# A change to a kernel

A Trainium2 kernel in Tile. Each change is traced through the code before it is run; then its result is given, and at the end why.

## The inputs

From the reference program:

~~~python
D_MODEL = 1024
BATCH = 1
SEQ = 128
DEPTH = 1
DEC_BATCH = 1
DEC_SEQ = 1024
PAST_LEN = 128
GRID_W = 64
MIX_WIDTH = D_MODEL
ATT_WIDTH = MIX_WIDTH // 2
SSM_WIDTH = MIX_WIDTH - ATT_WIDTH
HEAD_DIM = 64
N_ATT_HEADS = ATT_WIDTH // (2 * HEAD_DIM)
SSM_GROUP = 16
N_SSM_GROUPS = SSM_WIDTH // SSM_GROUP
SSM_STATE = 64
IN_WIDTH = 3 * ATT_WIDTH + SSM_WIDTH
D_FF = -(-8 * D_MODEL // (3 * 256)) * 256
N_MOD = 6
Q_BLOCK = 128
ROPE_BASE = 10000.0
NORM_EPS = 1e-6
kernel_name = "hybrid_diffattn_s5_prefix_dit_step"
~~~

The reference program's inputs, by name, type and shape:

~~~text
x_prompt: float32 [1, 128, 1024]
x_sample: float32 [1, 1024, 1024]
cache_k: float32 [1, 1, 128, 8, 64]
cache_v: float32 [1, 1, 128, 4, 128]
state_ssm_re: float32 [1, 1, 2, 32, 64]
state_ssm_im: float32 [1, 1, 2, 32, 64]
c: float32 [1, 1024]
c_ctx: float32 [1024]
w_mod: float32 [1, 1024, 6144]
b_mod: float32 [1, 6144]
norm_g: float32 [1, 4, 1024]
w_in: float32 [1, 1024, 2048]
lam_params: float32 [1, 4, 64]
subln_g: float32 [1, 128]
ssm_lambda_re: float32 [1, 2, 32, 64]
ssm_lambda_im: float32 [1, 2, 32, 64]
ssm_log_step: float32 [1, 2, 32]
ssm_b_re: float32 [1, 2, 32, 64, 16]
ssm_b_im: float32 [1, 2, 32, 64, 16]
ssm_c_re: float32 [1, 2, 32, 16, 64]
ssm_c_im: float32 [1, 2, 32, 16, 64]
ssm_d: float32 [1, 2, 512]
w_glu: float32 [1, 512, 512]
b_glu: float32 [1, 512]
w_o: float32 [1, 1024, 1024]
w_ffn_in: float32 [1, 1024, 5632]
w_ffn_out: float32 [1, 2816, 1024]
~~~

## The kernel

This version passes the check below. Parts that the changes do not touch are left out, as marked.

~~~python
import math
from contextlib import ExitStack
import numpy as np
import concourse.bass as bass
import concourse.tile as tile
from concourse import mybir
from concourse.masks import make_identity
from concourse._compat import with_exitstack
F32 = mybir.dt.float32
F32R = mybir.dt.float32r
BF16 = mybir.dt.bfloat16
I32 = mybir.dt.int32
# ... lines 13 to 16 left out
P = 128
D = 1024
# ... lines 19 to 23 left out
GC = 16
# ... lines 25 to 34 left out
NT = 9
NTOK = NT * P
NQ = NG // 4
NW = 256
EPS = 1e-6
LAM_INIT = 0.8 - 0.6
NKEY = NTOK
KC = 384
NB = 288
# ... lines 44 to 59 left out
):
    nc = tc.nc
    V, A, G, PE, DMA = nc.vector, nc.scalar, nc.gpsimd, nc.tensor, nc.sync
    def pool(name, bufs=1, space=None, side=None):
# ... lines 64 to 86 left out
    q_s = [dr.tile([P, ATT], F32, name=f"q_s{t}") for t in range(NT)]
    k_s = [dr.tile([P, ATT], F32, name=f"k_s{t}") for t in range(NT)]
    v_s = [dr.tile([P, ATT], F32, name=f"v_s{t}") for t in range(NT)]
# ... lines 90 to 94 left out
    o_s = [dr.tile([P, 4, P], F32, name=f"o_s{t}") for t in range(NT)]
    x1_s = [dr.tile([P, D], F32, name=f"x1_s{t}") for t in range(NT)]
# ... lines 97 to 114 left out
        V.tensor_single_scalar(yi, v.bitcast(I32), 1, op=ALU.logical_shift_right)
# ... lines 116 to 128 left out
    def rsqrt1s(pl, cols):
        ts = []
        for ss, scale, tag in cols:
            v, y, f = [pl.tile([P, 1], F32, tag=tag + n, name=tag + n) for n in "vyf"]
            yi = pl.tile([P, 1], I32, tag=tag + "i", name=tag + "i")
            ts.append([v, y, f, yi, yi.bitcast(F32)])
        for (v, y, f, yi, cur), (ss, scale, tag) in zip(ts, cols):
# ... lines 136 to 219 left out
    A.activation(silc[:, :, 0:2].rearrange("p k m -> p m k"), cc, AF.Silu)
# ... lines 221 to 235 left out
    def split_win(c0, kp):
        raw = win_raw.pop((c0, kp))
        pl = p1c if (CHUNKS + [GLU]).index(c0) % 2 else pw1
        wh = pl.tile([P, 2, NW], F32R, tag="wh", bufs=4, name="wh")
        wl = pl.tile([P, 2, NW], F32R, tag="wl", bufs=4, name="wl")
        A.copy(wh, raw)
        V.tensor_sub(wl, raw, wh)
        win_w[c0, kp] = (wh, wl)
# ... lines 244 to 252 left out
    GLU = 2048
# ... lines 254 to 261 left out
    def win_split(n):
        for _ in range(n):
            if wpos["split"] < len(WSEQ):
# ... lines 265 to 268 left out
                later.append(lambda: win_load(max(0, wpos["split"] + 2 - wpos["load"])))
# ... lines 270 to 300 left out
    ss = p0.tile([P, NT], F32, name="ss")
# ... lines 302 to 304 left out
        A.activation(jx, xt[t], AF.Square, accum_out=ss[:, t:t + 1])
# ... lines 306 to 328 left out
    def h_part(gi, k, eng):
# ... lines 330 to 333 left out
        pt = h0p.pop((gi, k))
# ... lines 335 to 338 left out
        elif eng == "V":
# ... lines 340 to 396 left out
    def win_mm(c0, t, tag=None):
        ps = (ps0.tile([P, 512], F32, tag=tag, bufs=1, name="ps_in") if tag else
              ps1.tile([P, 512], F32, tag="mm", bufs=3, name="ps_in"))[:, 0:NW]
        (a, off), (b, _) = hh[t], hl[t]
        for k in range(KD):
            w = win_w[c0, k // 2]
            wh, wl = w[0][:, k % 2, :], w[1][:, k % 2, :]
            la, lb = a[k][:, off:off + P], b[k][:, off:off + P]
            PE.matmul(ps, la, wh, start=(k == 0), stop=False)
            PE.matmul(ps, la, wl, start=False, stop=False)
            PE.matmul(ps, lb, wh, start=False, stop=(k == KD - 1))
            yield ps
    def win_evac(c0, t, ps):
        if c0 >= 1536:
# ... lines 411 to 415 left out
            else:
                st = p1c.tile([P, NW], F32, tag="st", bufs=3, name="st")
                A.copy(st, ps)
                later.append(lambda: DMA.dma_start(u_c[:, cu:cu + NW], st))
# ... lines 420 to 442 left out
        later.append(store)
# ... lines 444 to 453 left out
    def mod_out(j):
        rows = mod_rows(psm0.pop(j))
# ... lines 456 to 459 left out
        for i, n in enumerate(("sh1", "sc1")):
# ... lines 461 to 468 left out
    def step0(mms, ks):
        for k in ks:
            for n, g in enumerate(mms):
# ... lines 472 to 479 left out
    for d, cols in enumerate(((0, NCH), (NCH - 1, NS - 1))):
# ... lines 481 to 522 left out
    A.activation(cs, tr, AF.Sin, scale=0.5)
# ... lines 524 to 572 left out
    r2, rl = th[:, 1, :], tl[:, 1, :]
    V.tensor_scalar(ta, r2, 12288.0, -12288.0, ALU.add, ALU.add)
    V.tensor_sub(tb, r2, ta)
# ... lines 576 to 602 left out
    for b0 in range(0, NQD, 8):
# ... lines 604 to 608 left out
        if b0 == 0:
            for i, o in enumerate((pw[:, 0, 1, :], pw[:, 1, 1, :], fre, fim)):
# ... lines 611 to 651 left out
    for r, src in enumerate((c_re, c_im)):
        DMA.dma_start(craw[:, :, r, :], src[0].rearrange("d g c p -> (d g) c p"))
    for r, src in enumerate((b_re, b_im)):
# ... lines 655 to 680 left out
    def evac0(mms, t):
        win_evac(CHUNKS[0], t, out0.pop(mms))
# ... lines 683 to 782 left out
    def after(f):
        later.append(lambda: later.append(f))
    def build(pb2, Q, d, st):
        def prod(dst, i1, i2, m0, nm):
            s = slice(4 * d, 4 * d + 4)
            v = [prm[:, Q, i, s, None, :].to_broadcast([P, 4, nm, GC]) for i in (i1, i2)]
            a = [apw[:, r, Q, s, m0:m0 + nm][:, :, :, None].to_broadcast([P, 4, nm, GC]) for r in (0, 1)]
            tmp = pb2.tile([P, 4, 9, GC], F32, tag="btmp", bufs=2, name="btmp")
            G.tensor_tensor(tmp[:, :, 0:nm], v[0], a[0], ALU.mult)
            V.tensor_mul(dst, v[1], a[1])
            V.tensor_add(dst, dst, tmp[:, :, 0:nm])
        sm = pb2.tile([P, 4, 8, GC], F32, tag="sm", bufs=2, name="sm")
        prod(sm, 0, 1, d, 8)
        o = pb2.tile([P, 4, 9, GC], F32, tag="out", bufs=5, name="out")
        prod(o, 2, 3, 0, 9)
        after(lambda: DMA.dma_start(mat_s[Q][:, d, 0:576], o.rearrange("p g m c -> p (g m c)")))
        st[d] = (o, sm)
    def build_pe(pb2, Q, d, st):
# ... lines 801 to 825 left out
        later.append(rest)
# ... lines 827 to 834 left out
    def ssm_pipe(sp, Q):
# ... lines 836 to 844 left out
        A.activation(f2, f0, AF.Identity, bias=magic)
# ... lines 846 to 856 left out
        A.activation(f2, f0, AF.Identity, bias=magic)
# ... lines 858 to 865 left out
        r0 = 32 * o
        for g4 in range(4):
            PE.transpose(puc[:, g4 * NCC:(g4 + 1) * NCC],
                         uc[r0:r0 + NCC, gi + g4].rearrange("p i c -> p (i c)"), ident[r0:r0 + NCC, r0:r0 + NCC])
# ... lines 870 to 879 left out
        def tmp(n):
            return sp.tile([P, 2, 2, NS], F32, tag=n, bufs=2, name=n)
        def rotate(x, d, s):
            tA, tB = tmp("tA"), tmp("tB")
# ... lines 884 to 887 left out
        def rot_in(d):
# ... lines 889 to 898 left out
            St = tmp("St")
# ... lines 900 to 911 left out
        def rot_out(d, St):
# ... lines 913 to 935 left out
            Hp.append(H)
# ... lines 937 to 972 left out
        later.append(store)
# ... lines 974 to 979 left out
        if Q % 2 == 1:
            pts = []
            for hf_ in range(2):
# ... lines 983 to 986 left out
                pts.append(pt)
            for hf_ in range(2):
                A.copy(zl_[o][:, hf_ * 512:(hf_ + 1) * 512], pts[hf_])
    def ssm_last(sp):
# ... lines 991 to 1000 left out
        for r, dst in enumerate((new_re, new_im)):
# ... lines 1002 to 1011 left out
    class Pipe:
        def __init__(self, makers, every):
            self.makers, self.every, self.live, self.n = list(makers), every, [], 0
        def step(self):
            if self.makers and self.n in self.every:
                self.live.append(self.makers.pop(0)())
            self.n += 1
            for n, g in enumerate(list(self.live)):
# ... lines 1020 to 1027 left out
    def mod_steps(pl):
# ... lines 1029 to 1035 left out
        for n, (s, k) in enumerate(mseq):
# ... lines 1037 to 1043 left out
            if k == 1:
                if s in (0, 3):
                    br = pl.tile([P, 2, NW], F32, tag="br", bufs=1, name="br")
                    for i, src in enumerate((b_mod[0:1, MSEC[s]:MSEC[s] + D], norm_g[0, 1 + s // 3 * 2:2 + s // 3 * 2, :])):
                        DMA.dma_start(br[:, i, :], bass.AP(tensor=src.tensor, offset=src.offset,
                                                           ap=[[NW, 4], [0, 32], [1, NW]]))
            if k == KD - 1:
# ... lines 1051 to 1053 left out
                if s in (0, 3):
                    def gates(s=s, br=br, rows=rows):
# ... lines 1056 to 1060 left out
                        later.append(store)
                    later.append(gates)
# ... lines 1063 to 1075 left out
    def kv_steps(ktp):
# ... lines 1077 to 1088 left out
        def split(n):
            if n >= len(seq):
                return
            kin = kins.pop(seq[n])
# ... lines 1093 to 1099 left out
        for n, t in enumerate(seq):
            split(n + 1)
            ks = kss.pop(n)
# ... lines 1103 to 1130 left out
    def glu_mm(pl, c, late=0):
        zh, zl = zsp.pop(c)
        n = min(KC, L_LAT - c * KC)
        for m in range(4):
            ps = ps_t("pg") if m >= 4 - late else ps1.tile([P, 512], F32, tag="mm", bufs=3, name="pg")
            for k in range(4):
                wh, wl = win_w[GLU, m // 2 * 2 + k // 2]
                msl = slice(m % 2 * P, m % 2 * P + P)
                PE.matmul(ps[:, :KC], wh[:, k % 2, msl], zh[:, k, :], start=(k == 0), stop=False)
                PE.matmul(ps[:, :KC], wh[:, k % 2, msl], zl[:, k, :], start=False, stop=False)
# ... lines 1141 to 1146 left out
            later.append(lambda g=g, m=m: DMA.dma_start(z2_s[c][:, m, :], g))
            yield
            if m:
                later.pop(0)()
        later.pop(0)()
    def front_side():
# ... lines 1153 to 1167 left out
        while later:
            later.pop(0)()
# ... lines 1170 to 1203 left out
    STEPS = [(c0, t) for c0 in CHUNKS[1:] for t in range(NT)]
    EVERY = (0, 2, 5, 7, 10, 12, 15, 18)
    for s, (c0, t) in enumerate(STEPS):
        ci = 1 + s // NT
# ... lines 1208 to 1234 left out
    def rsqrt_pool(pl, ss, n, scale, tag, bufs=1, split=False):
# ... lines 1236 to 1271 left out
    def q_trans(t, h):
        pt = ps_t("pq").bitcast(F32R)
        for m in range(2):
            for i, s in enumerate((tl_[t]["qh"], tl_[t]["ql"])):
# ... lines 1276 to 1280 left out
    def dims(t):
        return (NT, 3, KC, kvd["l"]) if t < CH else (1, 1, P, kvd["c"])
    def qk(i, m):
# ... lines 1284 to 1299 left out
        u["S"].append(S)
        V.tensor_reduce(u["mx"][:, m:m + 1], S[:, 0:nc3, 0:cw], mybir.AxisListType.XY, ALU.max, negate=True)
    def ex_(i, m):
# ... lines 1303 to 1308 left out
        u["p"].append(p)
# ... lines 1310 to 1330 left out
    def pv(i):
        t, h = units[i]
        nk = dims(t)[0]
        u = us.pop(i)
# ... lines 1335 to 1354 left out
    def o_store(t):
        d = tl_.pop(t)
# ... lines 1357 to 1388 left out
    def wo_mm(t):
        ps = psw.tile([P, 2, 512], F32, tag="mm", bufs=3, name="pso")
        mh, ml = ts_[t]["mh"], ts_[t]["ml"]
        for k in range(KD):
            for i, (l, r) in enumerate(((mh, woh), (mh, wol), (ml, woh))):
# ... lines 1394 to 1407 left out
    vt = vp.tile([P, NT, ATT], F32, name="vt")
# ... lines 1409 to 1453 left out
    for i in range(NH - 2, N):
# ... lines 1455 to 1489 left out
        if j < N:
# ... lines 1491 to 1496 left out
            if tj + 1 < NT:
                q_trans(order[tj + 1], h)
            if h == NH - 1 and tj + 2 < NT:
# ... lines 1500 to 1502 left out
            if h == NH - 1 and tj + 2 < NT:
# ... lines 1504 to 1521 left out
        if i >= NH:
# ... lines 1523 to 1533 left out
            if h == 0 and ti + 2 < NT:
# ... lines 1535 to 1537 left out
    def post_a(n, mid=None, pl=None, x1=None):
        t = order[n]
        d = ts_[t]
        pl = pl or pmx
        st = pl.tile([P, 1], F32, tag="st", bufs=2, name="st")
        d["x1"] = pl.tile([P, D], F32, tag="x1", bufs=2, name="x1") if x1 is None else x1
        A.activation(d["x1"], d["ps"], AF.Square, accum_out=st)
        r = rsqrt1(pl, st, 1.0 / D, "ra")
        if mid:
            mid()
        V.scalar_tensor_tensor(d["x1"], d["ps"], r, gg1[0 if t < CH else 1], ALU.mult, ALU.mult)
        V.tensor_add(d["x1"], d["x1"], d["xr"])
# ... lines 1550 to 1558 left out
    def post_t(n):
        d = ts_[order[n]]
        d["pt"] = []
        for h in range(2):
# ... lines 1563 to 1566 left out
            d["pt"].append(pt)
    def post_c(n):
        if "pt" not in ts_[order[n]]:
            post_t(n)
        d = ts_.pop(order[n])
        mi = 0 if order[n] < CH else 1
        for h in range(2):
            pt = d["pt"][h]
            for j in range(4):
                k = 4 * h + j
                c = n * P
                while c < (n + 1) * P:
                    e = min((n + 1) * P, (c // NB + 1) * NB)
                    q = c // NB
                    dst = quart[q % 2]["A%d%d" % (1 + q // 2, 1 + h)]
                    A.activation(dst[:, j, c - q * NB:e - q * NB], pt[:, j * P + c - n * P:j * P + e - n * P],
                                 AF.Identity, bias=mods["sh2"][:, mi, k:k + 1], scale=mods["sc2"][:, mi, k:k + 1])
                    c = e
# ... lines 1585 to 1589 left out
    o_norm(tp)
    ts_[order[0]]["xr"] = xr0
    post_a(0, None, pa, pa.tile([P, NKEY], F32, tag="p0", bufs=2, name="x1")[:, 0:D])
    second = wo_mm(order[1])
    for _ in range(4):
        next(second)
    o_store(tp)
    post_b(0, pa, pa.tile([P, NKEY], F32, tag="p1", bufs=1, name="xn")[:, 0:D])
    for _ in second:
        pass
    post_t(0)
    mx_split(order[2])
    mx_load(order[3])
    pa_es.close()
    vp_es.close()
    kvd["es"].close()
    rp_es, rp = pool("rp", side="right")
    w0_es, w0 = pool("w0", side="right")
    pm_es, pmx = pool("pmx", side="right")
    slots = {"r": rp}
    def slot(tag, shape=(P, 4, NB), dt=F32R):
        return slots[tag[0]].tile(list(shape), dt, tag=tag, bufs=1, name=tag)
    quart = [{n: slot(f"r{4 * b + i}", dt=F32) for i, n in enumerate(("A11", "A12", "A21", "A22"))} for b in range(2)]
    aop = {}
    def a_split(n, b, src, th, tl, eng=None):
        h, l = slot(th), slot(tl)
        A.copy(h, src)
        (eng or V).tensor_tensor(l, src, h, ALU.subtract)
        aop[n, b] = (h, l)
    SUMS = {"S3": ("A11", "A21", "A11"), "S1": ("A21", "A22", "A21"), "S2": ("A22", "A11", "A22"),
            "S4": ("A12", "A22", "A12")}
    def a_sum(b, which, eng):
        x, y, out = [quart[b][n] for n in SUMS[which]]
        eng.tensor_tensor(out, x, y, ALU.add if which == "S1" else ALU.subtract)
    def s_split(which, b, th, tl, eng=None):
        a_split(which, b, quart[b][SUMS[which][2]], th, tl, eng)
    def xr_load(n):
        xr = pmx.tile([P, D], F32, tag="xr", bufs=1, name="xr")
        DMA.dma_start(xr, x_rows(order[n]))
        ts_[order[n]]["xr"] = xr
    post_c(0)
    gg1[0] = pmx.tile([P, D], F32, tag="gg", bufs=1, name="gg")
    DMA.dma_start(gg1[0], gate_s[0][0:1, :].to_broadcast([P, D]))
    raw, wop = {}, {}
    wlp = {}
    wring = [("w0", i) for i in range(6)]
    wpool = {"w0": w0}
    wslot = {}
    def w_load(f):
        if f >= NF:
            return
        for i, kh in ((0, 0), (1, 0), (1, 1), (0, 1)):
            raw[f, i, kh] = wpool["w0" if f % 2 == 0 else "wl"].tile([P, 4, P], F32, tag=f"raw{f % 2}{i}{kh}", bufs=1,
                                                                    name="raw")
            DMA.dma_start(raw[f, i, kh], wfi[:, 4 * kh:4 * kh + 4, i * DFF + f * P:i * DFF + (f + 1) * P])
    def w_split(f, n, src):
        pl, i = wring.pop(0)
        wslot[f, n] = [(pl, i), 2]
        h, l = [wpool[pl].tile([P, 4, P], F32R, tag=f"w{x}{i}", bufs=1, name=f"w{x}") for x in "hl"]
        A.copy(h, src)
        V.tensor_sub(l, src, h)
        wop[f, n] = (h, l)
    def w_step(f, s, e=None):
        if f >= NF:
            return
        e = e or (G if f < 2 else V)
        r11, r12, r21, r22 = raw[f, 0, 0], raw[f, 1, 0], raw[f, 0, 1], raw[f, 1, 1]
        if s == 0:
            w_split(f, 1, r11)
        elif s == 1:
            e.tensor_tensor(r11, r12, r11, ALU.subtract)
            t2 = wlp["t2"] = w0.tile([P, 4, P], F32, tag="t2", bufs=1, name="t2")
            e.tensor_tensor(t2, r22, r11, ALU.subtract)
            w_split(f, 6, t2)
        elif s == 2:
            w_split(f, 5, r11)
        elif s == 3:
            e.tensor_tensor(r12, r22, r12, ALU.subtract)
            w_split(f, 7, r12)
        elif s == 4:
# ... lines 1670 to 1675 stand in the diff
    wom = {}
    def wo_adv(n):
        m = wom.setdefault(n, [wo_mm(order[n]), 0])
        next(m[0])
        m[1] += 1
        if m[1] == KD:
            next(m[0], None)
    xr_load(1)
    mx_load(order[4])
    post_a(1)
    xr_load(2)
    w_load(0)
    wo_adv(2)
    mx_split(order[3])
    wo_adv(2)
    wo_adv(2)
    wo_adv(2)
    wo_adv(2)
    wo_adv(2)
    wo_adv(2)
    wo_adv(2)
    post_b(1)
    wo_adv(3)
    wo_adv(3)
    wo_adv(3)
    mx_load(order[5])
    post_a(2)
    mx_split(order[4])
    wo_adv(3)
    post_c(1)
    wo_adv(3)
    xr_load(3)
    post_b(2)
    wo_adv(3)
    xr_load(4)
    wo_adv(3)
    mx_load(order[6])
    wo_adv(3)
    wo_adv(4)
    post_a(3)
    wo_adv(4)
    mx_split(order[5])
# ... lines 1718 to 1724 stand in the diff
    wo_adv(4)
    wo_adv(4)
    wo_adv(4)
    wo_adv(4)
    post_a(4)
    mx_split(order[6])
    wo_adv(5)
    post_c(3)
# ... lines 1733 to 1740 stand in the diff
    wo_adv(5)
    wo_adv(5)
    wo_adv(5)
    mx_load(order[8])
    post_a(5)
    wo_adv(6)
    a_split("A11", 0, quart[0]["A11"], "r8", "r9", V)
    mx_split(order[7])
    wo_adv(6)
    xr_load(6)
# ... lines 1751 to 1760 stand in the diff
    wo_adv(6)
    post_a(6)
    wo_adv(7)
    wo_adv(7)
    post_c(5)
    mx_split(order[8])
    wo_adv(7)
    wo_adv(7)
    xr_load(7)
    wo_adv(7)
    wo_adv(7)
    wo_adv(7)
    post_b(6)
    xr_load(8)
    wo_adv(8)
    wo_adv(7)
    post_a(7)
    wo_adv(8)
    post_c(6)
# ... lines 1780 to 1792 stand in the diff
    pw_es.close()
    lp_es, lp = pool("lp", side="left")
    wl_es, wl = pool("wl", side="left")
    slots["l"] = lp
# ... lines 1797 to 1803 stand in the diff
    tmp_pool = {}
    later = []
    def tmp(n, b, f):
        x = n + "x" if f == b == 1 and n in ("s1", "sg") else n
        return (wl if x in ("s1", "sg") else tmp_pool[b]).tile([P, NB], F32, tag=f"{x}{b}", bufs=1, name=n)
    def g_store(f, b, h, g):
        later.append(lambda: DMA.dma_start(g_s[f][:, (2 * h + b) * NB:(2 * h + b + 1) * NB], g))
    un = {}
    def prod(f, i, b):
        u = un.setdefault((f, b), {})
        ps = u[i] = psf_.tile([P, 512], F32, tag="m", bufs=6, name=f"m{i}")[:, 0:NB]
        (ah, al), (wh, wl_) = aop[MUL[i][0], b], wop[f, i]
        for k in range(4):
            for j, (w, a) in enumerate(((wh, ah), (wh, al), (wl_, ah))):
                PE.matmul(ps, w[:, k, :], a[:, k, :], start=(k == 0 and j == 0), stop=(k == 3 and j == 2))
        w = wslot[f, i]
        w[1] -= 1
        if w[1] == 0:
            wring.append(w[0])
        def ready(n, *need, into=None):
            if n not in u and all(x in u for x in need):
                u[n] = u[into] if into else tmp(n, b, f)
                return True
        if ready("s1", 1):
            A.copy(u["s1"], u[1])
        if ready("u2", 6, "s1"):
            V.tensor_add(u["u2"], u[6], u["s1"])
        if ready("u4", 5, "u2"):
            V.tensor_add(u["u4"], u[5], u["u2"])
        if ready("u3", 7, "u2"):
            V.tensor_add(u["u3"], u[7], u["u2"])
        if ready("c", 5, "u3", "u4", into="u2"):
            V.tensor_add(u["c"], u[5], u["u3"])
        if ready("g2", 4, "u3", into="u3"):
            V.tensor_add(u["g2"], u[4], u["u3"])
            A.activation(u["g2"], u["g2"], AF.Silu)
        if ready("sg", 2, "s1"):
            V.tensor_add(u["sg"], u[2], u["s1"])
            A.activation(u["sg"], u["sg"], AF.Silu)
        if ready("g1", 3, "u4", into="u4"):
            V.tensor_add(u["g1"], u[3], u["u4"])
        if "g1" in u and "sg" in u and u.setdefault("d1", True):
            V.tensor_mul(u["g1"], u["g1"], u["sg"])
            g_store(f, b, 0, u["g1"])
            u["d1"] = False
        if "g2" in u and "c" in u and u.setdefault("d2", True):
            V.tensor_mul(u["g2"], u["g2"], u["c"])
            g_store(f, b, 1, u["g2"])
            u["d2"] = False
    def flush():
        now, later[:] = list(later), []
# ... lines 1855 to 1931 stand in the diff
        return tag, slot(tag, shape, dt)
    HEAD = 1
    chunks = [(0,), (1, 2), (3, 4), (5, 6), (7, 8)]
    NPAIR = sum(len(c) for c in chunks)
    TAIL = list(range(HEAD + 2 * NPAIR, NF))
    fo, W2, acc, wraw = {}, {}, {}, {}
    def take(shape, dt):
        big = int(np.prod(shape[1:])) > 1024
        tag = next((x for x in free if big != (x[0] == "p")), free[0])
        assert not (big and tag[0] == "p")
        free.remove(tag)
        return tag, slot(tag, shape, dt)
    def fo_load(f):
        fo[f] = dict(w=take((P, D), F32), g=take((P, NTOK), F32))
        DMA.dma_start(fo[f]["w"][1], wfo[:, f, :])
        DMA.dma_start(fo[f]["g"][1], g_s[f])
    def fo_split(f, n):
        tag, x = fo[f][n]
        h, l = [take((P, D if n == "w" else NTOK), F32R) for _ in range(2)]
        A.copy(h[1], x)
        V.tensor_sub(l[1], x, h[1])
        fo[f][n] = (h, l)
        free.append(tag)
    def fo_drop(f):
        d = fo.pop(f)
        for n in "gw":
            free.extend(x[0] for x in d[n])
    def fo_mm(ps, grp, i, halves):
        m = [(f, a, b) for f in grp for a, b in ((0, 0), (0, 1), (1, 0))]
        for n, (f, a, b) in enumerate(m):
            for hf_ in halves:
                PE.matmul(ps[:, hf_, :], fo[f]["g"][a][1][:, i * P:(i + 1) * P],
                          fo[f]["w"][b][1][:, hf_ * 512:(hf_ + 1) * 512], start=(n == 0), stop=(n == len(m) - 1))
    def w2_load(p):
        r = wraw[p] = [take((P, 2, 512), F32) for _ in range(3)]
        f = HEAD + 2 * p
        for k in range(2):
            DMA.dma_start(r[k][1].rearrange("p a n -> p (a n)"), wfo[:, f + k, :])
    def w2_tasks(p):
        at = {1: (0, 0), 7: (0, 1), 2: (1, 0), 3: (1, 1), 5: (2, 0), 6: (2, 1), 4: (1, 0)}
        W2[p] = {}
        def x(n):
            i, j = at[n]
            return wraw[p][i][1][:, j, :]
        def sub(o, a, b):
            G.tensor_tensor(x(o), x(a), x(b), ALU.subtract)
        def split(n):
            w = W2[p][n] = take((P, 2, 512), F32R)
            A.copy(w[1][:, 0, :], x(n))
            V.tensor_sub(w[1][:, 1, :], x(n), w[1][:, 0, :])
            if len(W2[p]) == 7:
                free.extend(t[0] for t in wraw.pop(p))
        return ([lambda: sub(5, 7, 1), lambda: sub(7, 3, 7), lambda: sub(6, 3, 5)] +
                [lambda n=n: split(n) for n in (1, 6, 2)] + [lambda: sub(4, 2, 6)] +
                [lambda n=n: split(n) for n in (3, 5, 4, 7)])
    def w2_drop(p, ns=range(1, 8)):
        free.extend(W2[p].pop(n)[0] for n in ns)
    units = [[(c, q, k) for q in range(4) for k in range(len(ch))] for c, ch in enumerate(chunks)]
    for c, u in enumerate(units):
        u.insert(len(u) if c == len(chunks) - 1 else len(u) // 2, (c, 8, 0))
    place = [i for u in units for i in range(len(u))]
    units = [x for u in units for x in u]
    g2 = {}
    def g2_load(s):
        if s >= len(units):
            return
        c, q, k = units[s]
        x = take((P, 2, 2, P) if q == 8 else (P, 7, P), F32)
        g2[s] = dict(x=x)
        for m, p in enumerate(chunks[c] if q == 8 else chunks[c][k:k + 1]):
            for j in range(2):
                src = g_s[HEAD + 2 * p + j].rearrange("p (t n) -> p t n", n=P)
                if q == 8:
                    DMA.dma_start(x[1][:, m, j, :], src[:, q, :])
                else:
                    DMA.dma_start(x[1][:, 1:3, :] if j else x[1][:, 0:4:3, :], src[:, q:q + 5:4, :])
    def g2_sums(s):
        if s >= len(units) or units[s][1] == 8 or "sum" in g2[s]:
            return
        g2[s]["sum"] = True
# ... lines 2012 to 2016 left out
    def g2_split(s):
# ... lines 2018 to 2025 left out
        free.append(tag)
        g2[s] = (h, l)
    GOP = {1: 0, 2: 1, 4: 2, 3: 3, 5: 4, 6: 5, 7: 6}
    def mm2(ps, s, p, n, ix, start, stop):
        h, l = [t[1][:, ix] if isinstance(ix, int) else t[1][:, ix[0], ix[1]] for t in g2[s]]
        w = W2[p][n][1]
        for j, (x, y) in enumerate(((h, w[:, 0, :]), (h, w[:, 1, :]), (l, w[:, 0, :]))):
            PE.matmul(ps, x, y, start=(start and j == 0), stop=(stop and j == 2))
    bg, urgent, pst2 = [], [], {}
    def unit(s):
        c, q, k = units[s]
        pairs = chunks[c]
        if q == 8:
            groups = [[[(p, n, (m, i)) for m, p in enumerate(pairs) for n, i in z]
                       for z in (((2, 1),), ((5, 0), (3, 1)))],
                      [[(p, 1, (m, 0)) for m, p in enumerate(pairs)]]]
# ... lines 2042 to 2047 left out
        for gi, g in enumerate(groups):
# ... lines 2049 to 2051 left out
            for j, z in enumerate(g):
                j = 1 - j if q < 8 and gi == 2 else j
                for x, (p, n, ix) in enumerate(z):
                    mm2(ps[:, j, :], s, p, n, ix, first and x == 0, last and x == len(z) - 1)
                    for _ in range(min(2, len(urgent))):
                        urgent.pop(0)()
                    for _ in range(0 if urgent else -(-len(bg) // left)):
                        bg.pop(0)()
# ... lines 2060 to 2067 left out
        free.extend(x[0] for x in g2.pop(s))
# ... lines 2069 to 2074 left out
    for f in range(2, NF):
        for n, i in enumerate(ORD):
            flush()
            if wsteps:
                w = wsteps.pop(0)
                w_step(*w)
                if w[1] == 6:
                    later.append(lambda f=w[0] + 2: w_load(f))
            if f == NF - 1:
                if n == 1:
                    fo_load(0)
                elif n == 2:
                    w2_load(0)
                elif n == 3:
                    bg.extend([lambda: fo_split(0, "w"), lambda: fo_split(0, "g")] + w2_tasks(0))
                elif n == 5:
                    g2_load(0)
            for b in range(2):
                if bg:
                    bg.pop(0)()
                prod(f, i, b)
            if f == NF - 1:
                free.extend(FREE[i])
    flush()
# ... lines 2099 to 2106 left out
    acc2 = [[px.tile([P, n, 512], F32, name=f"acc{q}{i}") for i, n in enumerate((2, 2, 2, 1))] for q in range(4)]
    acc8 = [px.tile([P, 2, 512], F32, name="acc8"), px.tile([P, 1, 512], F32, name="acc8x")]
    free.extend(f"p{i}" for i in range(3))
# ... lines 2110 to 2116 left out
    bg.extend([lambda: g2_sums(0), lambda: g2_split(0), lambda: g2_sums(1), lambda: w2_load(1)] + tk1[:H1] +
              [lambda: g2_split(1), lambda: g2_sums(2)] + tk1[H1:])
    for n, i in enumerate((4, 0, 5, 1, 6, 2, 7, 3, 8)):
        ps = pso.tile([P, 2, 512], F32, tag="o", bufs=4, name="fo")
# ... lines 2121 to 2126 left out
        for _ in range(HP):
            if bg:
                bg.pop(0)()
# ... lines 2130 to 2134 left out
    def x1_load(n):
        if n < NT:
# ... lines 2137 to 2144 left out
    for s, (c, q, k) in enumerate(units[:-1]):
        flush()
# ... lines 2147 to 2155 left out
        elif not last:
# ... lines 2157 to 2162 left out
            elif u == 7:
                mid = tk2[:3]
            elif u == 8:
# ... lines 2166 to 2178 left out
        if u == 0 and c > 1:
            urgent.extend(pre + post + tk2[MD:])
# ... lines 2181 to 2183 left out
        while urgent:
            urgent.pop(0)()
# ... lines 2186 to 2192 left out
    def gate_rows2():
        out = []
        for m in range(2):
            g = take((P, D), F32)[1]
            DMA.dma_start(g, gate_s[1][m:m + 1, :].to_broadcast([P, D]))
            out.append(g)
        return out
    gg2 = gate_rows2()
    xt.extend(take((P, D), F32)[1] for _ in range(2))
# ... lines 2202 to 2205 left out
    def fin_a(n):
        s = px.tile([P, 1], F32, tag="s1", bufs=4, name="s1")
        A.activation(xt[0], acc_of(n), AF.Square, accum_out=s)
# ... lines 2209 to 2216 left out
    def fin_b(ns):
        rs = rsqrt1s(px, [(x1r[n][1], 1.0 / D, f"rc{n % 2}") for n in ns])
        for n, r in zip(ns, rs):
            x, a = x1r.pop(n)[0], acc_of(n)
# ... lines 2221 to 2225 left out
            later.append(store)
    for n in range(NT - 1):
        flush()
# ... lines 2229 to 2231 left out
        ps = pso.tile([P, 2, 512], F32, tag="o", bufs=4, name="fo")
        fo_mm(ps, TAIL, seq[n], (0, 1))
        if n in PA:
# ... lines 2235 to 2237 left out
            free.append(t[0])
# ... lines 2239 to 2241 left out
        for _ in range(2):
            if rest:
                rest.pop(0)()
        if n in FB:
            fin_b(FB[n])
    flush()
    n = NT - 1
# ... lines 2249 to 2257 left out
    ps = []
    for hf_ in range(2):
        ps.append(pso.tile([P, 2, 512], F32, tag="o", bufs=4, name="fo"))
        fo_mm(ps[hf_], TAIL, seq[n], (hf_,))
    (xa, sa, fa), (xb, sb, fb) = x1r.pop(n - 2), x1r.pop(n - 1)
# ... lines 2263 to 2268 left out
    A.activation(fb, fb, AF.Copy, scale=rb)
# ... lines 2270 to 2298 left out
def kernel(**inputs):
# ... lines 2300 to 2306 left out
    named += list(zip(("rope_cos", "rope_sin"), _rope_tables()))
    for name, value in named:
        a = np.ascontiguousarray(value)
        arrays[f"in_{name}_dram"] = a
        args.append(nc.dram_tensor(f"in_{name}_dram", a.shape, _mybir.dt.from_np(a.dtype), kind="ExternalInput").ap())
    for i, (shape, dtype) in enumerate(_OUTS):
        dt = _mybir.dt.from_np(np.dtype(dtype))
        args.append(nc.dram_tensor(f"out_{i}_dram", shape, dt, kind="ExternalOutput").ap())
# ... lines 2315 to 2318 left out
~~~

## The check

Each version is built for the chip and then run in the instruction-level simulator with its race detector on. The run must end, and the outputs must be finite and agree with the reference within bounds. A version can fail by a data race, a semaphore race, a deadlock, NaN or inf, wrong values, a read of memory that it has not written, or a refusal by the build. The simulator fills memory that was never written with NaN and refuses most reads of bytes that still belong to an earlier tile. Tile gives a tile its slot at its first write; tiles of one tag take their slots in the order in which the code first writes them, while other ready work may be reordered; a deadlock over slots is found when the kernel is built.

## Change 1, to the kernel above

~~~diff
--- before.py
+++ after.py
@@ -1670,6 +1670,8 @@
             w_split(f, 2, r21)
         elif s == 5:
             w_split(f, 3, r22)
+        elif s == 7:
+            w_split(f, 8, r12)
         else:
             e.tensor_tensor(r21, r21, wlp["t2"], ALU.subtract)
             w_split(f, 4, r21)
@@ -1718,7 +1720,7 @@
     w_step(0, 0)
     post_c(2)
     post_b(3)
-    w_step(0, 1, V)
+    w_step(0, 4)
     xr_load(5)
     wo_adv(4)
     wo_adv(4)
@@ -1733,8 +1735,8 @@
     mx_load(order[7])
     post_b(4)
     wo_adv(5)
-    w_step(0, 2)
-    w_step(0, 3)
+    w_step(0, 7)
+    w_step(0, 5)
     wo_adv(5)
     wo_adv(5)
     wo_adv(5)
@@ -1751,10 +1753,9 @@
     post_c(4)
     post_b(5)
     wo_adv(6)
-    w_step(0, 4)
     wo_adv(6)
     wo_adv(6)
-    w_step(0, 6)
+    a_split("A11", 1, quart[1]["A11"], "r12", "r13", V)
     a_split("A12", 0, quart[0]["A12"], "r10", "r11", G)
     wo_adv(6)
     wo_adv(6)
@@ -1780,13 +1781,9 @@
     wo_adv(8)
     wo_adv(8)
     wo_adv(8)
-    a_sum(0, "S3", G)
     post_b(7)
+    a_sum(0, "S3", V)
     wo_adv(8)
-    a_split("A22", 0, quart[0]["A22"], "r12", "r13", V)
-    a_sum(0, "S1", G)
-    a_sum(0, "S2", G)
-    a_sum(0, "S4", G)
     wo_adv(8)
     wo_adv(8)
     pmh_es.close()
@@ -1797,7 +1794,9 @@
     wpool["wl"] = wl
     wring.append(("wl", 6))
     w_load(1)
-    post_a(NT - 1, lambda: s_split("S1", 0, "l0", "l1"))
+    a_split("A12", 1, quart[1]["A12"], "l10", "l11", V)
+    a_split("A21", 0, quart[0]["A21"], "l12", "l13", V)
+    post_a(NT - 1)
     psw_es.close()
     psf_es, psf_ = pool("psf", space=PSUM)
     MUL = {1: ("A11", 1), 2: ("A12", 2), 3: ("S4", 3), 4: ("A22", 4), 5: ("S1", 5), 6: ("S2", 6), 7: ("S3", 7)}
@@ -1855,77 +1854,99 @@
         for x in now:
             x()
     tmp_pool[0] = wl
-    a_split("A11", 1, quart[1]["A11"], "l8", "l9", G)
-    prod(0, 4, 0)
+    PL = {0: ("A11", "A12"), 1: ("A21", "A22")}
+    pl_ = {}
+    def plain_mm(b, h):
+        pl_[b, h] = []
+        for ns in ((1, 2), (8, 3)):
+            ps = psf_.tile([P, 512], F32, tag="m", bufs=6, name="mp")[:, 0:NB]
+            for x, (a, n) in enumerate(zip(PL[h], ns)):
+                (ah, al), (wh, wl_) = aop[a, b], wop[0, n]
+                for k in range(4):
+                    for j, (w, v) in enumerate(((wh, ah), (wh, al), (wl_, ah))):
+                        PE.matmul(ps, w[:, k, :], v[:, k, :], start=(x == 0 and k == 0 and j == 0),
+                                  stop=(x == 1 and k == 3 and j == 2))
+            pl_[b, h].append(ps)
+        if (b, h) == (1, 1):
+            wring.extend(wslot[0, n][0] for n in (1, 2, 3, 8))
+    def plain_ev(b, h):
+        g, u = pl_.pop((b, h))
+        o = tmp({(0, 0): "sg", (1, 0): "sg", (0, 1): "u3", (1, 1): "s1"}[b, h], b, 0)
+        A.activation(o, g, AF.Silu)
+        V.tensor_mul(o, u, o)
+        g_store(0, b, h, o)
+    plain_mm(0, 0)
+    a_split("A22", 0, quart[0]["A22"], "l8", "l9", V)
     post_c(NT - 2)
     w_load(2)
-    prod(0, 1, 0)
-    prod(0, 5, 0)
-    w_step(0, 5)
-    s_split("S2", 0, "l4", "l5", G)
-    a_split("A12", 1, quart[1]["A12"], "l10", "l11", V)
     post_b(NT - 1)
-    s_split("S3", 0, "l2", "l3", G)
-    prod(0, 1, 1)
-    s_split("S4", 0, "l6", "l7", V)
-    prod(0, 2, 1)
-    prod(0, 2, 0)
-    prod(0, 6, 0)
+    a_sum(0, "S1", V)
+    plain_mm(1, 0)
+    plain_ev(0, 0)
+    a_sum(0, "S2", V)
+    s_split("S1", 0, "l0", "l1", V)
     w_step(1, 0)
-    prod(0, 7, 0)
-    prod(0, 3, 0)
     w_step(1, 4)
+    s_split("S2", 0, "l4", "l5", V)
+    a_sum(0, "S4", V)
+    plain_mm(0, 1)
+    flush()
+    plain_ev(1, 0)
+    post_c(NT - 1)
+    a_split("A21", 1, quart[1]["A21"], "r3", "r2", V)
+    a_split("A22", 1, quart[1]["A22"], "l12", "l13", V)
     pm_es.close()
     w1_es, w1 = pool("w1", side="right")
     tmp_pool[1] = wpool["w1"] = w1
     wring.extend([("w1", i) for i in range(7, 10)])
+    prod(1, 1, 0)
+    s_split("S3", 0, "l2", "l3", V)
+    w_step(1, 1)
     flush()
-    prod(1, 1, 0)
-    post_c(NT - 1)
+    plain_ev(0, 1)
+    prod(1, 2, 0)
+    plain_mm(1, 1)
+    s_split("S4", 0, "l6", "l7", V)
+    prod(1, 1, 1)
+    w_step(1, 2)
     a_sum(1, "S3", V)
+    flush()
+    plain_ev(1, 1)
+    prod(1, 2, 1)
+    w_step(1, 3)
     a_sum(1, "S1", V)
-    prod(1, 1, 1)
-    a_split("A22", 1, quart[1]["A22"], "l12", "l13", V)
-    s_split("S1", 1, "l14", "r0", V)
-    prod(1, 2, 0)
-    prod(1, 2, 1)
     a_sum(1, "S2", V)
-    w_step(1, 1)
-    w_step(1, 2)
-    prod(0, 4, 1)
+    prod(1, 6, 0)
     s_split("S2", 1, "r3", "r1", V)
-    prod(0, 5, 1)
+    flush()
     prod(1, 5, 0)
-    s_split("S3", 1, "r2", "r6", V)
-    a_sum(1, "S4", G)
-    prod(0, 6, 1)
-    w_step(1, 3)
     w_step(1, 5)
-    s_split("S4", 1, "r4", "r7", V)
-    prod(0, 7, 1)
+    s_split("S3", 1, "r2", "r0", V)
     prod(1, 7, 0)
     w_step(1, 6)
-    prod(1, 6, 0)
-    prod(0, 3, 1)
+    a_sum(1, "S4", V)
+    s_split("S1", 1, "l14", "r4", V)
+    prod(1, 6, 1)
     w_load(3)
+    prod(1, 3, 0)
+    s_split("S4", 1, "r6", "r7", V)
+    prod(1, 4, 0)
+    flush()
+    w_step(2, 0)
+    prod(1, 7, 1)
     prod(1, 5, 1)
-    prod(1, 6, 1)
     flush()
-    prod(1, 3, 0)
-    w_step(2, 0)
-    prod(1, 4, 0)
     w_step(2, 1, V)
     prod(1, 3, 1)
     prod(1, 4, 1)
-    prod(1, 7, 1)
     flush()
     w_step(2, 2)
     ORD = (1, 6, 5, 7, 2, 3, 4)
     LEAD = 3
     wsteps = [(f, s) for f in range(2, NF) for s in range(7)][LEAD:]
-    FREE = {1: ("r8", "r9", "l8", "l9"), 6: ("l4", "l5", "r3", "r1"), 5: ("l0", "l1", "l14", "r0"),
-            7: ("l2", "l3", "r2", "r6"), 2: ("r10", "r11", "l10", "l11"), 3: ("l6", "l7", "r4", "r7"),
-            4: ("r12", "r13", "l12", "l13")}
+    FREE = {1: ("r8", "r9", "r12", "r13"), 6: ("l4", "l5", "r3", "r1"), 5: ("l0", "l1", "l14", "r4"),
+            7: ("l2", "l3", "r2", "r0"), 2: ("r10", "r11", "l10", "l11"), 3: ("l6", "l7", "r6", "r7"),
+            4: ("l8", "l9", "l12", "l13")}
     free = ["r5"]
     def take(shape, dt):
         tag = free.pop(0)
~~~

### Trace

1. Hunks in order.
   - `w_step` gains `s == 7`: `w_split(f, 8, r12)`, i.e. tags `wh{i}`/`wl{i}` from `wring`.
   - `w_step(0, 1, V)` becomes `(0, 4)`; `(0, 2)`, `(0, 3)` become `(0, 7)`, `(0, 5)`; `(0, 4)` and `(0, 6)` go away further down.
   - `a_split("A11", 1, ...)` moves to tags r12/r13, before `post_c(5)`.
   - `a_sum(0, "S3")` moves to V; the A22 split and the S1, S2, S4 sums leave that place.
   - New splits before `post_a(NT - 1)`: A12 of b=1 into l10/l11, and A21 of b=0 into l12/l13. The `mid` argument goes.
   - f=0 is computed plainly: `plain_mm` (PSUM tag "m", 6 slots), `plain_ev` (tags sg0, sg1, u30, s11), and a new order for f=1.
   - `FREE` is rewritten.

2. Algebra of f=0. `raw[f, i, kh]` gives r11=(0,0), r12=(1,0), r21=(0,1), r22=(1,1), where i is the gate or up half. Operands are w1=r11, w2=r21, w8=r12, w3=r22. For h=0, group `(1, 2)` gives A11·r11 + A12·r21. The old "sg" was m2+m1, which is the same product, and it went through Silu. Group `(8, 3)` gives A11·r12 + A12·r22, the up half. For h=1 the same holds with A21, A22. The store column `(2 * h + b) * NB` matches quarter q=2h+b in `post_c`. The product is right.

3. Are r11..r22 unmodified when split? Steps 0, 4, 7, 5 of f=0 only split. The subtractions are in steps 1, 3 and 6, which no longer run for f=0. All four reads precede `w_load(2)`, which reuses the raw0 tags. `wlp["t2"]` is now first set in `w_step(1, 1)` and read there and in `w_step(1, 6)`, before `w_step(2, 1, V)` makes the next one. Closed.

4. Are the quarters complete when split? NB=288: A11/A12 of b=1 cover tokens 288..575, needing `post_c(2..4)`; the A11 split follows `post_c(4)`. A21/A22 of b=0 cover 576..863, needing `post_c(4..6)`; S3, A21 and A22 of b=0 come after `post_c(6)`. A21/A22 of b=1 cover 864..1151, needing `post_c(8)`; that call now stands directly before both splits. Complete.

5. Sums write in place: S3 in A11, S1 in A21, S2 in A22, S4 in A12.
   - b=0: A11 is split long before S3. A21 is split before `a_sum(0, "S1", V)`, A22 before `a_sum(0, "S2", V)`, and A12 (r10/r11) before S4. S2 = A22 − (A11−A21) needs S3 first, which holds. S1 reads A22 before S2 overwrites it.
   - b=1: splits of all four come first, then S3, S1, S2, and S4 after the S2 and S3 splits. S4 reads A22 holding S2. The S1 split reads A21, which nothing changes after S1.
   
   Values are as before.

6. Does a reused slot cut off a reader? r3/r2 (quart[0] A22, A21) are taken by `a_split("A21", 1, ..., "r3", "r2", V)`. The last readers are `s_split("S2", 0)` and `a_sum(0, "S4")` for A22, and `s_split("S1", 0)` for A21; all are above it. The second takeover, `s_split("S2", 1, "r3", "r1")` and `s_split("S3", 1, "r2", "r0")`, follows `plain_mm(1, 1)`, the only reader of that A21 pair. r1 was read last by `s_split("S4", 0)`, r0 by `s_split("S3", 0)`; both come earlier. r4 (quart[1] A11) is read last by `s_split("S3", 1)`, before `s_split("S1", 1, "l14", "r4")`. r6 and r7 are A21 and A22 of b=1: A21 is last read by the S1 split, A22 by `a_sum(1, "S4")`; the S4 split into them comes next and reads r5. l12/l13 hold A21 of b=0 until `plain_mm(0, 1)`, above the A22 split of b=1. No later reader remains anywhere.

7. `wring` by hand. Start 0..5. f=0: n1→0, n2→1, n8→2, n3→3. Left [4,5], then wl 6. `w_step(1, 0)` takes 4, `(1, 4)` takes 5. After 7, 8, 9 are added: [6,7,8,9]. `(1, 1)` takes 6. `plain_mm(1, 1)` appends slots of (1,2,3,8): 0,1,3,2. `prod(1, 1, 1)` appends 4; `(1, 2)` takes 7; `prod(1, 2, 1)` appends 5; `(1, 3)` takes 8; `(1, 5)` takes 9; `(1, 6)` takes 0. `prod(1, 6, 1)` appends 6. `w_step(2, 0)` takes 1; 8 and 7 return; `(2, 1)` takes 3; 9 and 0 return; `(2, 2)` takes 2. Seven are free and three in use, for LEAD=3. No `pop` meets an empty list, and each reused slot's matmuls are already traced. `wslot[0, n][0]` is the (pool, i) tuple, the same kind that `prod` appends.

8. Order inside f=1. `w_step` runs 0, 4, 1, 2, 3, 5, 6: r21 is split before step 6 subtracts, r12 is changed in step 3 after step 1 used it, and r22 is only read. Every `prod(1, i, b)` finds its `wop` (for example w7 from step 3 before `prod(1, 7, 0)`, w4 from step 6 before `prod(1, 4, 0)`) and its `aop` key. `w_load(3)` comes after `(1, 6)`.

9. PSUM slots. `plain_mm` (0,0) and (1,0) hold 4; `plain_ev(0, 0)` frees 2; (0,1) brings 4; (1,0) is evacuated. For f=1 only m5 waits: in b=0 for m7, in b=1 m7 comes first and `ready("u3", 7, "u2")` consumes it at once; then m5 gives u4 before "c" overwrites u2. Six banks suffice. Each plain group has 24 matmuls, start only at x=k=j=0, in its own bank; the Trainium skill's PSUM page says such a first matmul clears the bits for its bank and quadrants, and no other group shares that bank. 288 fp32 are 1152 bytes, within 2 KiB.

10. Temporaries. `tmp("sg", 1, 0)` runs before `tmp_pool[1]` is set, but x in ("s1","sg") picks `wl` without evaluating the other branch. sg0: the store is flushed by the `flush()` before `plain_ev(1, 0)`, ahead of `prod(1, 2, 0)`. u30: stored by the flush before `plain_ev(1, 1)`, ahead of `prod(1, 7, 0)`. s11 and sg1 are not used by f=1, b=1, which takes the "x" tags. All of these tags and sizes existed, so no pool grows. `tensor_mul(o, u, o)` has one PSUM input on V, which is legal; GpSimd gets SBUF only.

11. `FREE` against live tags: A11 r8,r9,r12,r13; S2 l4,l5,r3,r1; S1 l0,l1,l14,r4; S3 l2,l3,r2,r0; A12 r10,r11,l10,l11; S4 l6,l7,r6,r7; A22 l8,l9,l12,l13; plus r5. Each matches the split calls, without duplicates. `post_c(NT - 1)` now precedes `pm_es.close()`, so it reads nothing of a closed pool; the body of `post_b` is left out, but its order relative to `post_c(NT - 2)` is unchanged.

12. Weighing. No step left a fault. The riskiest new access is the double use of r3/r2 for A21 of b=1, closed by `a_sum(0, "S4", V)` above it and `plain_mm(1, 1)` before `s_split("S2", 1, "r3", "r1", V)`. A leftover risk is the scheduler meeting a slot cycle through unseen pool lines, which nothing printed suggests. The forecast is a pass.

Verdict before the run: it passes the check (chance of passing: 88 in 100).

### Result

The version passed the check. It also gave the right result on a Trainium2 chip.

## Why change 1 passed

A near version deadlocked:

~~~text
DeadlockException: Deadlock detected!
Tile r3_9727 (needed by I-9729, InstTensorCopy from kernel.py::1616) is waiting for a slot of tag 'r3' (without tag= or offset=, a tile's tag is its name) of pool 'rp' (bufs=1); all of that tag's slots are held by r3_8594.
If the tiles on a line above must be live at the same time, raise bufs= for their tag or give some of them another tag.
  line 2336, in kernel: with _tile.TileContext(nc) as tc:
~~~

From that version to this one:

~~~diff
--- before.py
+++ after.py
@@ -1889,4 +1889,5 @@
     w_step(1, 4)
     s_split("S2", 0, "l4", "l5", V)
+    a_sum(0, "S4", V)
     plain_mm(0, 1)
     flush()
@@ -1906,5 +1907,4 @@
     prod(1, 2, 0)
     plain_mm(1, 1)
-    a_sum(0, "S4", V)
     s_split("S4", 0, "l6", "l7", V)
     prod(1, 1, 1)
~~~

The tight place is tag r3, which has one slot (`bufs=1`). `quart[0]["A22"]` is r3, and `a_sum(0, "S4", V)` reads it, since `SUMS["S4"]` is `("A12", "A22", "A12")`. `a_split("A21", 1, quart[1]["A21"], "r3", "r2", V)` starts with `A.copy(h, src)` into a new r3 tile. Under the stated rule, a tile takes its slot at its first write. Tile frees the slot only when every accessor of the old tile is done.

Here the S4 sum stands before `plain_mm(0, 1)`, so every reader of the old A22 precedes that copy. In the near version it stood after `plain_mm(1, 1)`, behind the new r3 tile. The message fits: `r3_9727`, needed by an `InstTensorCopy`, waits while `r3_8594` holds the slot. The message names neither the missing reader nor the full cycle. The S4 sum is the only line that differs, and it is the only reader of the old r3 tile that comes after the copy, so the copy waits for it. How the cycle closes is inferred: on V the sum likely stands behind the split's subtract, and that subtract needs the copy.

The rule of the first write comes from the account of Tile under "The check", and the message shows the slot still held. The passing version also gave the right result on the chip; the near version yielded no program.

The trace in hindsight. The forecast was right. Step 6 decided it: it lists `s_split("S2", 0)` and `a_sum(0, "S4")` as the last readers of the old r3 and places both above the takeover; step 12 names the same access as the riskiest. One statement in step 6 is false: `plain_mm(1, 1)` as "the only reader of that A21 pair". The split's own `tensor_tensor(l, src, h, ALU.subtract)` also reads the r3 tile; it too comes before the second takeover. The ring in step 7 recounts to 4, 5, 6, 8, 7, 9, 0 free and 1, 3, 2 in use. Step 11 leaves the body of `post_b` unseen. The result settles step 12's doubt about a slot cycle through lines left out.

To carry over. When a change gives a new tile the tag of a still-used tile in a `bufs=1` pool, list every accessor of the old tile, including in-place sums that take it only as second operand, and check that each stands before the new tile's first write, or else depends neither on that write nor on work behind it, by data, by a slot, by its engine's order or otherwise.
